# A change to a kernel

A Trainium2 kernel in raw Bass. Each change is traced through the code before it is run; then its result is given, and at the end why.

## The inputs

From the reference program:

~~~python
D_MODEL = 2048
BATCH = 1
SEQ = 256
DEPTH = 2
MIX_WIDTH = 2048
CONV_WIDTH = 1024
CONV_KERNEL = 31
MOBA_HEADS = 8
MOBA_HEAD_DIM = 128
MOBA_WIDTH = MOBA_HEADS * MOBA_HEAD_DIM
MOBA_BLOCK = 256
MOBA_TOPK = 3
MOBA_QCHUNK = 32
EVEN_IN = 3 * CONV_WIDTH + 4 * MOBA_WIDTH
DSA_HEADS = 16
DSA_HEAD_DIM = 128
DSA_WIDTH = DSA_HEADS * DSA_HEAD_DIM
Q_LORA = 512
KV_LORA = 256
IDX_HEADS = 16
IDX_DIM = 64
DSA_TOPK_MAX = 256
DSA_QCHUNK = 128
ODD_IN = Q_LORA + KV_LORA + IDX_DIM + IDX_HEADS + DSA_WIDTH
N_EVEN = (DEPTH + 1) // 2
N_ODD = DEPTH // 2
EPS = 1e-6
DEPTH_2 = 1
CHUNK = 64
GDN_HEAD_DIM = 128
GDN_WIDTH = D_MODEL // 2
GDN_HEADS = GDN_WIDTH // GDN_HEAD_DIM
SC_WIDTH = D_MODEL - GDN_WIDTH
GDN_CONV = 4
SC_CONV = 3
FFN_CONV = 3
N_MEM = 256
XATTN_HEADS = 4
XATTN_HEAD_DIM = D_MODEL // XATTN_HEADS
D_FF = ((8 * D_MODEL // 3 + 255) // 256) * 256
N_MIX_IN = 4 * GDN_WIDTH + 2 * GDN_HEADS + 3 * SC_WIDTH
_drawn_inputs = setup_inputs
def setup_inputs(seed=0):
    out = dict(first_inputs(seed))
    for name, value in second_inputs(seed + 1).items():
        if name != "x":
            out[name + "_2"] = value
    return out
def setup_inputs(seed=0):
    import zlib
    import numpy as np
    out = dict(_drawn_inputs(seed))
    spreads = {}
    factors = {'even_norm': 7.387,
     'even_b_glu': 8.0,
     'even_b_dw': 5.939,
     'even_conv_ln_g': 8.0,
     'even_conv_ln_b': 8.0,
     'even_b_pw': 6.928,
     'odd_norm': 4.069,
     'odd_q_norm': 5.566,
     'odd_kv_norm': 8.0,
     'odd_ik_ln_g': 5.506,
     'odd_ik_ln_b': 6.53,
     'mix_norm_2': 3.703,
     'gdn_out_norm_2': 34.821,
     'xattn_norm_2': 8.0,
     'mem_norm_2': 8.0,
     'ffn_norm_2': 21.149,
     'final_norm_2': 7.853}
    for name, (base, spread) in spreads.items():
        noise = np.random.default_rng([zlib.crc32(name.encode()), seed]).standard_normal(out[name].shape)
        drawn = base * np.exp(spread * noise) if base else spread * noise
        out[name] = jnp.asarray(drawn.astype(out[name].dtype))
    for name, factor in factors.items():
        out[name] = (out[name] * factor).astype(out[name].dtype)
    return out
~~~

## The kernel

This version passes the check below. Parts that the changes do not touch are left out, as marked.

~~~python
from contextlib import ExitStack, contextmanager
import numpy as np
import concourse.bass as bass
from concourse import mybir
F32 = mybir.dt.float32
F32R = mybir.dt.float32r
ACT = mybir.ActivationFunctionType
ALU = mybir.AluOpType
AX_X = mybir.AxisListType.X
P = 128
T = 256
TT = T // P
D = 2048
# ... lines 14 to 19 left out
HEADS = 8
MOBA_SCALE = DSA_SCALE = 128 ** -0.5
TAKEN = -3.0e38
DSA_HEADS = 16
# ... lines 24 to 28 left out
CHUNK = 64
# ... lines 30 to 32 left out
XT = D // XH // P
D_FF = 5632
FT = D_FF // P
A_ODD, A_X = HEADS, HEADS + DSA_HEADS
FFN_PARTS = [(0, 16), (16, 16), (32, 12)]
WIDE = 4 * P
V_AHEAD = 7
NORMS = ("even_norm", "odd_norm", "mix_norm", "x_norm", "mem_norm", "ffn_norm")
# ... lines 41 to 47 left out
    def __init__(self, name, units, kt, staged=False, wide=False):
        self.name, self.units, self.kt, self.staged, self.wide = name, units, kt, staged, wide
# ... lines 50 to 69 left out
        g.n0, g.s0, g.c0, g.d0, g.f0, g.w0 = n, st, c, paired, f, w
# ... lines 71 to 82 left out
        self.eng, self.sem, self.n, self.reg = eng, sem, 0, None
# ... lines 84 to 91 left out
        n0 = self.n
# ... lines 93 to 116 left out
        for name, src in table:
# ... lines 118 to 123 left out
class Steps:
    def __init__(self):
        self.count, self.place, self.order = {}, {}, []
# ... lines 127 to 138 left out
        both, first, second = (0, 1), (0,), (1,)
# ... lines 140 to 176 left out
        self.place[name, key] = (eng, self.count[eng])
        self.order.append((eng, name, key))
    def of(self, eng, first=0):
        return [(name, key) for e, name, key in self.order if e == eng][first:]
def build(nc, a, out):
    S = segments()
# ... lines 183 to 186 left out
    def place(name, shape, dt=F32, off=None):
        size = int(np.prod(shape[1:])) * (2 if dt == mybir.dt.bfloat16 else 4)
        if off is None:
            off, at[0] = at[0], (at[0] + size + 31) // 32 * 32
        assert base + off + size <= nc.sbuf_usable_end, (name, base + off + size - nc.sbuf_usable_end)
        return nc.alloc_sbuf_tensor_at(name, shape, dt, offset=base + off)
    KB = 1024
# ... lines 194 to 205 left out
    H_OFF = at[0]
    h_cat = place("h_cat", [P, KT, 2, T], F32R)
    h_hi, h_lo = h_cat[:, :, 0, :], h_cat[:, :, 1, :]
    stage = place("stage", [P, STG, PAD + T])
    prm = place("prm", [P, TABLES * P])
    ident = place("ident", [P, P])
# ... lines 212 to 217 left out
    tok_rstd = place("tok_rstd", [P, TT])
# ... lines 219 to 223 left out
    SCR = at[0]
    at[0] += 8 * KB + 256
    AR = at[0]
    xs = place("xs", [P, 2, TT, WIDE], off=SCR)
# ... lines 228 to 231 left out
    qe = place("qe", [P, HEADS, T], off=AR + 8 * KB)
# ... lines 233 to 236 left out
    bg = place("bg", [P, HEADS, T], off=AR + 32 * KB)
# ... lines 238 to 242 left out
    gate = place("gate", [P, DSA_HEADS, T], off=AR)
    qo = place("qo", [P, DSA_HEADS, T], off=AR + 16 * KB)
    ckv = place("ckv", [P, CKT, T], off=AR + 32 * KB)
    cq = place("cq", [P, QT, T], off=AR + 36 * KB)
    dbias = place("dbias", [P, TT, T], off=AR + 36 * KB)
    ik = place("ik", [P, T], off=AR + 40 * KB)
    iw = psq
# ... lines 250 to 256 stand in the diff
    cq_cat = place("cq_cat", [P, QT, 2, T], F32R, off=AR + 16 * KB)
    cq_hi, cq_lo = cq_cat[:, :, 0, :], cq_cat[:, :, 1, :]
    iq = place("iq", [P, 8, T], off=AR + 24 * KB)
    relu = place("relu", [P, 2, TT, T], off=SCR)
    isum = place("isum", [P, TT, T], off=SCR + 4 * KB)
    iwork = place("iwork", [P, TT, T], off=SCR + 6 * KB)
# ... lines 263 to 313 left out
    def p_slot(a_):
        return (a_ - A_ODD) % 3 if A_ODD <= a_ < A_X else a_ % 2
    def p_tile(a_):
        return p_third[:] if p_slot(a_) == 2 else pe_p[:, p_slot(a_)]
    ps = [nc.alloc_psum_tensor(f"ps{i}", [P, 512], F32) for i in range(8)]
    acc = ps[0:ACC]
# ... lines 320 to 327 stand in the diff
             "idx_ready", "relu_ready", "idx_added", "top_ready", "ql_ready", "ql_drained", "vd_ready", "vd_drained",
             "qkv_silu", "masks_ready", "state_zero", "gdn_pe", "gdn_act", "gdn_dve", "gdn_loaded",
             "mem_loaded", "mem_scaled", "ffn_silu", "ffn_prod", "act_ready",
             "act_chain", "dve_chain", "pool_chain"]
    sem = {n: nc.alloc_semaphore(n) for n in names}
# ... lines 333 to 345 left out
    H_GROUPS = {"conv": 0, "qe": 2, "ya": 4, "cq": 6, "cq_again": 7, "gate": 8, "gdn": 12, "xattn": 16}
# ... lines 347 to 349 left out
    def gate_tile(k):
        cat, first = gate_group(k // 4)
# ... lines 352 to 359 left out
    def emptied(g, units, add=0):
# ... lines 361 to 363 left out
    def gated_tile(g, jj):
        to, first = {"e_gt": (sig, 0), "e_gt1": (sig, 4), "e_bgate": (bg, 0), "e_agate": (ag, 0), "o_gate0": (gate, 0), "o_gate1": (gate, 8),
# ... lines 366 to 369 left out
    def chunk_src(g, c, k):
# ... lines 371 to 384 left out
        if g.name in start:
            w, col = start[g.name]
# ... lines 387 to 397 left out
    def wide_src(g, i, b):
# ... lines 399 to 401 left out
        w, col, t0 = where[g.name]
# ... lines 403 to 416 left out
    def load_rows(eng, row, loaded_):
        t, r, name, src = row
# ... lines 419 to 470 left out
    def _(pool):
# ... lines 472 to 483 left out
        for half in range(2):
# ... lines 485 to 500 left out
            load_uv(h)
        for s in range(DSA_HEADS - UKS):
# ... lines 503 to 509 stand in the diff
            v = mat[m][:, cols]
            if len(pattern) == 2:
# ... lines 512 to 514 left out
        first, second, both = slice(0, CHUNK), slice(CHUNK, P), slice(0, P)
# ... lines 516 to 535 left out
        pool.wait_ge(sem["h_ready"], H_GROUPS["gdn"] + 4)
# ... lines 537 to 554 left out
        pool.dma_start(gain_out[:], a["final_norm_2"].unsqueeze(0).to_broadcast([P, D])).then_inc(sem["gain_out_loaded"], 16)
# ... lines 556 to 563 left out
    assert S["x_out"].w0 % 2 == 0
    K_FIRST = S["g_out"].k0
    TURNS = {k: ((ps[6], ps[7], ps[2], ps[3]), 0, False) for k in (0, 1, 2, 5)}
    TURNS[4] = ((ps[0], ps[1], ps[6], ps[7]), K_FIRST, True)
    TURNS[3] = ((ps[0], ps[1], ps[6], ps[7]), 0, True)
    norm_at = {0: 0, 1: 1, 2: 2, 4: 3, 3: 4, 5: 5}
    scaled_at = {0: 0, 1: 1, 2: 2, 3: 3, 5: 4}
    HALVED = {1: 0, 2: 1, 5: 2}
    def turn_bank(norm, p):
        return TURNS[norm][0][p % 4]
    def turned_tiles(norm, p):
        return (p + TURNS[norm][1] // 2) % 8
    PRM_BANK = 4
# ... lines 577 to 583 left out
    def _(pe):
        mm = nc.tensor.matmul
        def unit(g, j, n, i=None, rhs=None, tiles_ready=None, norm=None, read=None):
            slot, m = n % WHL, width(g, j)
            k0 = n if i is None else n + WHL * i
            pe.wait_ge(*((sem["first_lo"], 1) if i is None and n == 0 else (sem["lo_ready"], k0 + 1)))
            if i is not None:
                pe.wait_ge(*emptied(g, n - g.n0 - ACC + 1, WHL * i))
            elif g.f0 + j >= ACC:
                before, at = seg_of_narrow[g.f0 + j - ACC]
                pe.wait_ge(*emptied(before, at + 1))
            cat = h_cat if rhs is None else rhs
            o = bank(g, n)
            for step in range(g.kt):
                k = step
                if tiles_ready is not None and k % 4 == 0:
                    pe.wait_ge(sem["h_ready"], tiles_ready + k // 4 + 1)
                if norm is not None:
                    k = (step + TURNS[norm][1]) % g.kt
                    if step % 2 == 0:
                        pe.wait_ge(sem["ht_ready"], 8 * norm_at[norm] + step // 2 + 1)
                    if norm == 0 and step == 8:
                        pe.wait_ge(sem["lo_ready"], 1)
                first, end = step == 0, step == g.kt - 1
                if g.paired:
                    mm(o[:, 0:2 * T], whi[slot][:, k, :], flat(cat[:, k]), start=first, stop=False)
                    ins = mm(o[:, T:2 * T], wlo[slot][:, k, :], cat[:, k, 0, :], start=False, stop=end)
                else:
# ... lines 612 to 618 stand in the diff
            ins.then_inc(sem["acc_ready"], 1)
        def seg(name, tiles_ready=None, rhs=None, also=None, norm=None, read=None):
            g = S[name]
            straight = g.units % 4 != 0 or g.name == "o_small" or also
            for j in range(g.units if straight else 4):
                unit(g, j, g.n0 + j, None, rhs, tiles_ready if j == 0 else None, norm if j == 0 else None,
# ... lines 625 to 631 left out
        def wide_unit(g, j, cat, tiles_ready, act0, parts=range(TT), tile=None):
# ... lines 633 to 635 left out
            for t in parts:
# ... lines 637 to 639 left out
                for kk in range(g.kq):
                    step = q * g.kq + kk
                    k = (step + g.k0) % g.kt
                    if c == 0 and t == 0:
                        if tiles_ready is not None and step % 4 == 0:
                            pe.wait_ge(sem["h_ready"], tiles_ready + step // 4 + 1)
                        if act0 is not None and k % 2 == 0:
                            pe.wait_ge(sem["act_ready"], act0 + k // 2 + 1)
                    first, end = step == 0, step == g.kt - 1
                    hi, lo = quarter(whi[slot], g, kk), quarter(wlo[slot], g, kk)
# ... lines 650 to 653 left out
                if q == 3 and t == 0:
                    ins.then_inc(sem["row_ready"], 1)
            if t == TT - 1:
                ins.then_inc(sem["acc_ready"], 1)
        def wide_seg(name, cat=None, tiles_ready=None, act0=None, first=0, norm=None, rows_apart=False, tile=None):
            g = S[name]
            if rows_apart:
                for j in range(first, g.units - 4):
# ... lines 662 to 667 stand in the diff
                wide_unit(g, j, h_cat if cat is None else cat, tiles_ready, act0, tile=tile)
                if norm is not None and j >= 12:
                    turn(norm, 2 * (j - 12))
                    turn(norm, 2 * (j - 12) + 1)
        def turn(norm, p):
            n = 8 * norm_at[norm] + p
            b, o = turned_tiles(norm, p), turn_bank(norm, p)
            c, half = b // 2, b % 2
            if norm == 4:
                pe.wait_ge(sem["mem_scaled"], 2)
            else:
                pe.wait_ge(sem["scaled_dve"], 4 * scaled_at[norm] + c + 1)
                pe.wait_ge(sem["scaled_act"], 4 * scaled_at[norm] + c + 1)
            if p >= 4:
                pe.wait_ge(sem["ht_ready"], n - 3)
            for kk in range(2):
                k = 2 * b + kk
                for t in range(TT):
# ... lines 686 to 712 stand in the diff
        def turn_rows(t, o):
            r = COL["rows", t]
            return nc.tensor.transpose(o[:, 0:r], rows[0:r, t, :], ident[0:r, 0:r])
# ... lines 716 to 723 left out
        nc.tensor.transpose(ps[1][:, 0:GAIN], rows[0:GAIN, 0, :], ident[0:GAIN, 0:GAIN]).then_inc(sem["rows_turned"], 1)
# ... lines 725 to 749 left out
        def e_heads_beside(u0):
            def also(j):
                u_ = u0 + j
                if u_ == 1:
                    pe.wait_ge(sem["quarter_clear"], 1)
# ... lines 755 to 761 left out
                if 4 <= u_ < 4 + HEADS:
                    h = u_ - 4
                    pe.wait_ge(sem["pt_ready"], h + 1)
                    if h >= 2:
                        pe.wait_ge(sem["o_drained"], h - 1)
                    e_values(h, h).then_inc(sem["o_ready"], 1)
                if u_ == 10:
                    pe.wait_ge(sem["conv_total"], 1)
                    pe.wait_ge(sem["masked"], HEADS - 1)
                    mm(ps[2][:, 0:T], ones[:], xsq[:], start=True, stop=True).then_inc(sem["conv_mean"], 1)
                if u_ == 12:
                    pe.wait_ge(sem["conv_total"], 2)
                    pe.wait_ge(sem["masked"], HEADS)
                    mm(ps[3][:, 0:T], ones[:], xsq[:], start=True, stop=True).then_inc(sem["conv_var"], 1)
            return also
# ... lines 777 to 783 stand in the diff
            if j == 0:
                pe.wait_ge(sem["cq_sq"], 1)
# ... lines 786 to 831 left out
        for s in range(DSA_HEADS + 4):
# ... lines 833 to 865 left out
            if 4 <= s:
# ... lines 867 to 869 left out
                pe.wait_ge(sem["o_drained"], a_ - 1)
# ... lines 871 to 874 left out
            if s + V_AHEAD < DSA_HEADS:
                values(s + V_AHEAD)
            if s == DSA_HEADS:
# ... lines 878 to 884 stand in the diff
        A, B, C = (lambda hh: ps[2 + hh]), (lambda hh: ps[4 + hh]), (lambda hh: ps[6 + hh])
        def four(o, lhs, rhs, hh=None):
# ... lines 887 to 889 left out
        def turn4(o, src):
# ... lines 891 to 1039 left out
        pe.wait_ge(sem["ht_ready"], 8 * norm_at[4] + 6)
        seg("x_k", norm=4)
        wide_seg("x_v", norm=3)
        pe.wait_ge(sem["ht_ready"], 8 * norm_at[3] + 6)
# ... lines 1044 to 1074 left out
        def head_values(h):
            a_ = A_X + h
            pe.wait_ge(sem["pt_ready"], a_ + 1)
            pe.wait_ge(sem["o_drained"], a_)
            x_values(h, a_).then_inc(sem["o_ready"], 1)
        def heads_beside(j):
            for h in range(XH - 1):
                if j == XT * h + 4:
                    if h == 0:
                        pe.wait_ge(sem["emptied"], 2 * (S["x_v"].w0 + 4))
# ... lines 1085 to 1089 left out
        seg("x_q", norm=3, also=heads_beside, read="tiles_read")
        x_out = S["x_out"]
        pe.wait_ge(sem["masked"], A_X + 3)
        wide_unit(x_out, 0, h_cat, H_GROUPS["xattn"], None)
        head_scores(3)
# ... lines 1095 to 1101 stand in the diff
            wide_seg(f"f_down{p}", cat=act_cat, act0=BODY0[p], rows_apart=p == 2)
    @block.scalar
    def _(act):
        af = nc.scalar.activation
# ... lines 1106 to 1109 left out
        st = {"split": 1, "drained": 0, "squared": 0}
        def split(g, j, n, i=None):
            slot, m, kn = n % WHL, width(g, j), (n if i is None else n + 4 * i)
            c = g.c0 + (n - g.n0) // g.per_chunk
            act.wait_ge(loaded[c % RING], 16 * loads_to[c] + (0 if i is None else 16 * i))
            if i is not None or n >= WHL:
                act.wait_ge(sem["acc_ready"], kn - WHL + 1)
            if g.wide:
                size = g.kq * WIDE
                u0 = ((n - g.n0) % 2) * size
                af(flat(whi[slot])[:, 0:size], flat(ring[c % RING])[:, u0:u0 + size], ACT.Copy).then_inc(sem["hi_ready"], 1)
                return
            u0 = ((n - g.n0) % g.per_chunk) * P
            af(whi[slot][:, 0:g.kt, 0:m], chunk(c % RING, g)[:, :, u0:u0 + m], ACT.Copy).then_inc(sem["hi_ready"], 1)
        def drain(g, n, i=None):
# ... lines 1125 to 1129 left out
            src = bank(g, n)[:, T:2 * T] if g.paired else bank(g, n)[:, 0:T]
            at_j = bass.ds(jj, 1)
            if g.gated:
                if g.name == "e_bgate":
                    act.wait_ge(sem["conv_tap"], 2 * TAPS * (j // 2 + 1))
                ins = af(gated_tile(g, jj), src, ACT.Copy)
            elif g.staged:
                s, ks = g.s0 + j, g.s0 + j + (0 if i is None else 4 * i)
                act.wait_ge(sem["posted"], ks - STG + 1)
                ins = af(stage[:, s % STG, PAD:PAD + T], src, ACT.Copy)
            elif g.name in ("e_k", "e_q"):
# ... lines 1141 to 1147 stand in the diff
                elif j < QT + CKT:
                    ins = af(ckv[:, j - QT, :], src, ACT.Copy)
                elif j == 6:
                    ins = af(ik[:], src, ACT.Copy)
# ... lines 1152 to 1167 left out
            ins.then_inc(sem["drained"], 1)
# ... lines 1169 to 1182 left out
        def col(name, j=0):
            return prm[:, bass.ds(j + COL[name], 1)]
        def split_to(n1):
            for n in range(st["split"], n1):
                g, j = seg_of_unit[n]
                split(g, j, n)
            st["split"] = max(st["split"], n1)
# ... lines 1190 to 1222 left out
                act.wait_ge(sem["row_ready"], g.w0 + c + 1)
# ... lines 1224 to 1243 left out
        def wide_seg(name, beside):
            g = S[name]
            for j in range(g.units):
                split_to(g.n0 + j + 1)
                drain_to(g.n0 + j + 1 - LAG)
                if j >= 7 and j % 4 == 3:
                    beside(j // 4 - 1)
        def table_for_roots():
            af(root[:, 0, :], root[:, 0, :], ACT.Sqrt)
        def deviation(count, which=0):
            act.wait_ge(sem["totalled"], count)
            af(root[:, which, :], root[:, which, :], ACT.Sqrt, bias=eps[:], scale=1.0 / D).then_inc(sem["std_ready"], 1)
        def scaled(k, source, c, count=1):
            if c >= 2:
                act.wait_ge(sem["turned"], 8 * norm_at[k] + 2 * c - 2)
            af(xs[:, c % 2, 1, :], source, ACT.Copy, scale=tok_rstd[:, 1:2]).then_inc(sem["scaled_act"], count)
        def row_of(source, c):
            return source[:, 1, c * WIDE:(c + 1) * WIDE]
        def square_row(g, t):
            act.wait_ge(sem["emptied"], 2 * (g.w0 + 3) + t + 1)
            square(x[:, t, 3 * WIDE:], 0, t, 3)
# ... lines 1265 to 1285 stand in the diff
        def hi(k, p):
            act.wait_ge(sem["turned"], 8 * norm_at[k] + p + 1)
            b = turned_tiles(k, p)
            for kk in range(2):
                ins = af(h_hi[:, 2 * b + kk, :], turn_bank(k, p)[:, kk * T:(kk + 1) * T], ACT.Copy,
                         scale=col(NORMS[k], 2 * b + kk))
            ins.then_inc(sem["ht_hi"], 1)
# ... lines 1293 to 1307 left out
        def h_round(group0, groups, source, ready, tile0=0):
            for q in range(groups):
                ready(q)
                af(h_hi[:, tile0 + 4 * q:tile0 + 4 * q + 4], source(q), ACT.Copy).then_inc(sem["hhi_ready"], 1)
# ... lines 1312 to 1329 left out
        wide_seg("e_v", v_drain)
        section("e_bgate", 3)
        v_drain(1)
        def exp_step(a_):
            act.wait_ge(sem["max_ready"], a_ + 1)
            for qt in range(TT):
                v, k = p_tile(a_)[:, qt, :], p_slot(a_)
                ins = af(v, v, ACT.Exp, bias=small[:, k, qt:qt + 1], accum_out=small[:, k, 2 + qt:3 + qt])
            ins.then_inc(sem["exp_done"], 1)
        def pt_step(a_, pt, src, used, h):
            act.wait_ge(sem["pt_turned"], a_ + 1)
            if h >= 2:
                act.wait_ge(used, h - 1)
            af(pt[:, a_ % 2].rearrange("p a t -> p (a t)"), src[:], ACT.Copy).then_inc(sem["pt_ready"], 1)
# ... lines 1344 to 1354 stand in the diff
                    af(csq[:], conv[:], ACT.Square).then_inc(sem["conv_sq"], 1)
                if u_ == 15:
                    act.wait_ge(sem["conv_var"], 1)
                    af(rstd[:], ps[3][:, 0:T], ACT.Sqrt, bias=eps[:], scale=1.0 / CW).then_inc(sem["conv_std"], 1)
# ... lines 1359 to 1361 left out
        agate, pw, e_out = S["e_agate"], S["e_pw"], S["e_out"]
        split_to(pw.n0 + 1)
        drain_to(agate.n0 + 6)
        act.wait_ge(sem["conv_normed"], 1)
        for c in range(CT):
            af(conv[:, c, :], conv[:, c, :], ACT.Silu, bias=col("cln_b", c), scale=col("cln_g", c)).then_inc(sem["conv_silu"], 1)
        drain_to(agate.n0 + 7)
        functions_to("e_agate", 6)
        def conv_round(q):
            act.wait_ge(sem["agate_read"], q + 1)
            h_round(H_GROUPS["conv"] + q, 1, lambda _: conv[:, 4 * q:4 * q + 4],
                    lambda _: act.wait_ge(sem["conv_silu"], 4 * q + 4), 4 * q)
        def qe_round(q):
            if q == 0:
                act.wait_ge(sem["acc_ready"], agate.n0 + 8)
                act.wait_ge(sem["o_drained"], HEADS)
# ... lines 1378 to 1413 left out
                af(cq_hi[:], cq[:], ACT.Copy).then_inc(sem["hhi_ready"], 1)
# ... lines 1415 to 1429 left out
        act.wait_ge(sem["tiles_read"], 1)
# ... lines 1431 to 1444 left out
        def gate_round(q):
            act.wait_ge(sem["o_drained"], A_ODD + 4 * q + 4)
# ... lines 1447 to 1450 left out
            cat, first = gate_group(q)
            af(cat[:, first:first + 4, 0], gate[:, 4 * q:4 * q + 4], ACT.Copy).then_inc(sem["hhi_ready"], 1)
        for s in range(DSA_HEADS + 3):
            if s < DSA_HEADS:
                act.wait_ge(sem["ql_ready"], s + 1)
                if s >= 2:
                    act.wait_ge(sem["scores_ready"], A_ODD + s - 1)
                af(qlat[:, s % 2].rearrange("p a t -> p (a t)"), ql_bank(s)[:], ACT.Copy).then_inc(sem["ql_drained"], 1)
            if 1 <= s <= DSA_HEADS:
                exp_step(A_ODD + s - 1)
            if 3 <= s:
                pt_step(A_ODD + s - 3, pe_pt, ps[4], sem["o_ready"], A_ODD + s - 3)
# ... lines 1463 to 1472 left out
        wide_seg("o_out", mix_squares)
        drain_to(S["g_qkv"].n0)
        table_for_roots()
        square_row(S["o_out"], 0)
        act.wait_ge(sem["gained"], 7)
# ... lines 1478 to 1484 stand in the diff
        root_of(1, "totalled", 3, "std_ready")
        root_of(1, "totalled", 4, "std_ready", 1)
        halved_rows(2, 4, S["o_out"], [row_of(x, c) for c in range(3)] + [last_row])
# ... lines 1488 to 1579 left out
            af(h_hi[:, CT + 4 * q:CT + 4 * q + 4], ysc[:, 4 * q:4 * q + 4], ACT.Copy).then_inc(sem["hhi_ready"], 1)
# ... lines 1581 to 1593 left out
            af(h_hi[:, 4 * q:4 * q + 4], qkv[:, 4 * q:4 * q + 4], ACT.Copy).then_inc(sem["hhi_ready"], 1)
# ... lines 1595 to 1643 left out
                act.wait_ge(sem["tiles_read"], 3 + q + 1)
            else:
                act.wait_ge(sem["acc_ready"], S["x_q"].n0 + 16)
            act.wait_ge(sem["o_drained"], A_X + q + 1)
            af(h_hi[:, 4 * q:4 * q + 4], xk[:, 4 * q:4 * q + 4], ACT.Copy).then_inc(sem["hhi_ready"], 1)
# ... lines 1649 to 1697 left out
    def _(dve):
        ch = Chain(dve, sem["dve_chain"])
        tt, stt = nc.vector.tensor_tensor, nc.vector.scalar_tensor_tensor
        st = {"split": 1, "posted": 0}
        def col(name, j=0):
            return prm[:, bass.ds(j + COL[name], 1)]
# ... lines 1704 to 1731 left out
        def post(g, n, i=None):
# ... lines 1733 to 1736 left out
            at_j = bass.ds(jj % (2 * XT) if g.name == "x_q" else jj, 1)
            dve.wait_ge(sem["drained"], g.f0 + jj + 1)
# ... lines 1739 to 1772 left out
        def split_to(n1):
            for n in range(st["split"], n1):
                g, j = seg_of_unit[n]
                split(g, j, n)
            st["split"] = max(st["split"], n1)
# ... lines 1778 to 1805 left out
                    dve.wait_ge(sem["row_ready"], g.w0 + c + 1)
# ... lines 1807 to 1815 left out
        def wide_seg(name, beside, rows_apart=False):
            g = S[name]
            for j in range(g.units):
                if rows_apart and j == g.units - 1:
                    split_to(g.n0 + g.units)
                if j >= 7 and j % 4 == 3:
                    beside(j // 4 - 1)
                split_to(g.n0 + j + 1)
                post_to(g.n0 + j + 1 - LAG)
# ... lines 1825 to 1830 left out
        def lo(k, p):
            dve.wait_ge(sem["ht_hi"], 8 * norm_at[k] + p + 1)
# ... lines 1833 to 1836 left out
            ins.then_inc(sem["ht_ready"], 1)
        def scaled(k, source, c):
            if c >= 2:
                dve.wait_ge(sem["turned"], 8 * norm_at[k] + 2 * c - 2)
            nc.vector.tensor_scalar(xs[:, c % 2, 0, :], source[:, 0, c * WIDE:(c + 1) * WIDE], tok_rstd[:, 0:1], None,
                                    ALU.mult).then_inc(sem["scaled_dve"], 1)
        def first_rest(half):
            k = slice(8 * half, 8 * half + 8)
            dve.wait_ge(sem["first_hi"], half + 1)
            tt(wlo[0][:, k, :], chunk(0, order[0])[:, k, 0:P], whi[0][:, k, :].bitcast(F32), ALU.subtract)\
                .then_inc(sem["lo_ready" if half else "first_lo"], 1)
        def add_row(g, t):
            if t == 0:
                dve.wait_ge(sem["row_ready"], g.w0 + 4)
            else:
                dve.wait_ge(sem["acc_ready"], g.n0 + 16)
            v = x[:, t, 3 * WIDE:]
            tt(v, v, pair(g, 3)[t][:], ALU.add).then_inc(sem["emptied"], 1)
        def total_of(t, squared, which=0):
            dve.wait_ge(sem["squared"], squared)
            return nc.vector.tensor_reduce(root[:, which, t:t + 1], part[:, which, t], AX_X, ALU.add)
# ... lines 1858 to 1885 stand in the diff
                lo(k, 2 * c - 4), lo(k, 2 * c - 3)
                scaled(k, source, c)
            if k == 0:
                dve.wait_ge(sem["rows_turned"], 2)
                copy_params(range(1))
                split_to(2)
            for b in range(4, 8):
                lo(k, b)
        def norm(k, source, roots):
            total(SQUARES[k]).then_inc(sem["totalled"], 1)
            inverse(roots, tok_rstd).then_inc(sem["rstd_ready"], 1)
            dve.wait_ge(sem["rstd_ready"], roots)
            turned_rows(k, source)
        def h_rest(group0, q, source, tile0=0):
            dve.wait_ge(sem["hhi_ready"], group0 + q + 1)
            t = slice(tile0 + 4 * q, tile0 + 4 * q + 4)
            tt(h_lo[:, t], source, h_hi[:, t].bitcast(F32),
               ALU.subtract).then_inc(sem["h_ready"], 1)
# ... lines 1904 to 1927 left out
        def conv_taps(first, per_unit, from_unit=0):
# ... lines 1929 to 1939 left out
                        dve.wait_ge(sem["conv_tap"], n - 1)
                        ins = stt(o, win, w, o, ALU.mult, ALU.add)
                    ins.then_inc(sem["conv_tap"], 1)
# ... lines 1943 to 1954 left out
        def mask_step(a_, bias, scale, bank_=None):
# ... lines 1956 to 1958 left out
            src = (ps[2 + a_ % 2] if bank_ is None else bank_)[:]
# ... lines 1960 to 1967 left out
        def scale_step(a_):
            dve.wait_ge(sem["exp_done"], a_ + 1)
            k = p_slot(a_)
            ch.link(nc.vector.reciprocal(small[:, k, 4:6], small[:, k, 2:4]))
            tt(p_tile(a_), p_tile(a_), small[:, k, 4:6].unsqueeze(2).to_broadcast([P, TT, T]),
               ALU.mult).then_inc(sem["p_ready"], 1)
        def channel_sum(tiles):
            nc.vector.tensor_reduce(xsq[:], tiles[:].rearrange("p c t -> p t c"), AX_X, ALU.add).then_inc(sem["conv_total"], 1)
        def e_heads_beside(u0):
            taps = conv_taps(220, 7)
            def also(i, b):
                u_ = u0 + 4 * i + b
                if u_ == 0:
# ... lines 1981 to 1983 left out
                    ins.then_inc(sem["quarter_clear"], 1)
                if u_ < 4:
                    taps(0, b)
                if u_ == 9:
                    dve.wait_ge(sem["conv_tap"], TAPS * CT)
# ... lines 1989 to 2000 stand in the diff
                    channel_sum(csq)
                if u_ == 13:
                    dve.wait_ge(sem["conv_mean"], 1)
                    ch.link(nc.vector.tensor_scalar(psq[:], ps[2][:, 0:T], 1.0 / CW, None, ALU.mult))
                    mean = psq[:].unsqueeze(1).to_broadcast([P, CT, T])
                    tt(conv[:], conv[:], mean, ALU.subtract).then_inc(sem["conv_centred"], 1)
                if u_ == 15:
                    dve.wait_ge(sem["conv_std"], 1)
                    ch.link(nc.vector.reciprocal(rstd[:], rstd[:]))
                    dve.wait_ge(sem["conv_centred"], 1)
                    tt(conv[:], conv[:], rstd[:].unsqueeze(1).to_broadcast([P, CT, T]), ALU.mult)\
                        .then_inc(sem["conv_normed"], 1)
# ... lines 2013 to 2015 left out
        pw, e_out = S["e_pw"], S["e_out"]
# ... lines 2017 to 2057 left out
                dve.wait_ge(sem["hhi_ready"], H_GROUPS["cq"] + 1)
                tt(cq_lo[:], cq[:], cq_hi[:].bitcast(F32), ALU.subtract).then_inc(sem["h_ready"], 1)
# ... lines 2060 to 2098 left out
        dve.wait_ge(sem["hhi_ready"], H_GROUPS["cq_again"] + 1)
        tt(h_lo[:, 0:QT], cq[:], h_hi[:, 0:QT].bitcast(F32), ALU.subtract).then_inc(sem["h_ready"], 1)
# ... lines 2101 to 2104 left out
        def gate_rest(q):
            dve.wait_ge(sem["hhi_ready"], H_GROUPS["gate"] + q + 1)
            cat, first = gate_group(q)
            hi_, lo_ = cat[:, first:first + 4, 0], cat[:, first:first + 4, 1]
            tt(lo_, gate[:, 4 * q:4 * q + 4], hi_.bitcast(F32), ALU.subtract).then_inc(sem["h_ready"], 1)
# ... lines 2110 to 2113 left out
        for s in range(DSA_HEADS + 4):
# ... lines 2115 to 2118 left out
            if 4 <= s:
                h = s - 4
                dve.wait_ge(sem["o_ready"], A_ODD + h + 1)
                tt(gate[:, h, :], gate[:, h, :], O_BANKS[h % 2][:, 0:T], ALU.mult).then_inc(sem["o_drained"], 1)
            if s >= 10 and s % 2 == 0 and s < 18:
                split_to(S["o_out"].n0 + (s - 8) // 2)
# ... lines 2125 to 2133 stand in the diff
        def two_norms(t, squared, totalled, std, rstd, count):
            one, root1 = tok_rstd1[:, t:t + 1], root[:, 1, t:t + 1]
            total_of(t, squared).then_inc(sem[totalled], 1)
# ... lines 2137 to 2141 left out
            ch.link(inverse_of(t, std, count + 1, tok_rstd, 1))
            tt(tok_rstd[:, t:t + 1], tok_rstd[:, t:t + 1], one, ALU.mult).then_inc(sem[rstd], 1)
            dve.wait_ge(sem[rstd], count + 1)
        last = x[:, 1, 3 * WIDE:]
        add_row(S["o_out"], 0)
# ... lines 2147 to 2163 stand in the diff
        all4 = lambda m: m[:].unsqueeze(1).to_broadcast([P, 4, P])
        b4 = lambda bank_: bank_[:].rearrange("p (h c) -> p h c", h=4)
# ... lines 2166 to 2297 left out
        dve.wait_ge(sem["scaled_act"], 4 * 3)
# ... lines 2299 to 2304 left out
        dve.wait_ge(sem["ht_ready"], 8 * 3)
# ... lines 2306 to 2316 left out
            dve.wait_ge(sem["hhi_ready"], H_GROUPS["gdn"] + q + 1)
            k = slice(CT + 4 * q, CT + 4 * q + 4)
            tt(h_lo[:, k], ysc[:, 4 * q:4 * q + 4], h_hi[:, k].bitcast(F32), ALU.subtract).then_inc(sem["h_ready"], 1)
# ... lines 2320 to 2334 left out
            dve.wait_ge(sem["hhi_ready"], H_GROUPS["gdn"] + q + 3)
            k = slice(4 * q, 4 * q + 4)
            tt(h_lo[:, k], qkv[:, k], h_hi[:, k].bitcast(F32), ALU.subtract).then_inc(sem["h_ready"], 1)
# ... lines 2338 to 2374 left out
            ins.then_inc(sem["o_drained"], 1)
# ... lines 2376 to 2412 left out
                        dve.wait_ge(sem["gain_out_loaded"], 16)
# ... lines 2414 to 2426 left out
        total_of(0, SQUARES[6] - 1).then_inc(sem["half_totalled"], 1)
        inverse_of(0, "half_std", 5, tok_rstd).then_inc(sem["half_rstd"], 1)
        dve.wait_ge(sem["half_rstd"], 5)
# ... lines 2430 to 2459 left out
~~~

## The check

Each version is built for the chip and then run in the instruction-level simulator with its race detector on. The run must end, and the outputs must be finite and agree with the reference within bounds. A version can fail by a data race, a semaphore race, a deadlock, NaN or inf, wrong values, a read of memory that it has not written, or a refusal by the build. The simulator fills memory that was never written with NaN and refuses most reads of bytes that still belong to an earlier tile. The race detector takes semaphore waits and drains, with what follows from them, as order. Queue order serves between TensorE's matmuls and transposes, except in the row-tile case below; on another engine it does not order a compute instruction's write after an earlier compute instruction's read, whatever the distance. It also counts as data races, when nothing orders them, two engines on one PSUM bank and 32-partition quadrant, reads included; two matmuls from different row tiles of one tiling mode into one bank and quadrant; and two Pool instructions in which different Q7 cores both read or both write the same 16 partitions, the cores being counted from each operand's start partition. A wait on an engine's compute instruction covers its earlier compute instructions. Most reads of SBUF or PSUM bytes last written under another tensor's name are refused, padding included.

## Change 1, to the kernel above

~~~diff
--- before.py
+++ after.py
@@ -250,7 +250,7 @@
     ikt = xsq
     osq = place("osq", [P, 6, T], off=SCR)
     orq = place("orq", [P, 2, T], off=SCR + 6 * KB)
-    gain1 = place("gain1", [P, D], off=H_OFF + 20 * KB)
+    gain1 = place("gain1", [P, D], off=AR)
     gate_cat = place("gate_cat", [P, 8, 2, T], F32R, off=AR + 16 * KB)
     last_row = stage[:, 0:2, PAD:]
     iwt = place("iwt", [P, TT, IDX_HEADS], off=SCR + 8 * KB + 64)
@@ -320,8 +320,8 @@
     names = ["params_loaded", "tables_loaded", "tables_turned", "x_loaded00", "x_loaded01", "x_loaded10", "x_loaded11", "gain_loaded", "first_loaded", "first_hi", "first_lo", "consts_ready", "rows_turned", "params_ready",
              "hi_ready", "lo_ready", "acc_ready", "drained", "summed", "gated", "posted",
              "row_ready", "emptied", "squared", "gained", "totalled", "std_ready", "rstd_ready", "scaled_dve", "scaled_act", "turned",
-             "scaled_one", "half_totalled", "half_std", "half_rstd", "ht_hi", "ht_ready", "tiles_read", "agate_read", "hhi_ready", "h_ready", "x_normed", "gain1_loaded", "gain_out_loaded",
-             "conv_tap", "quarter_clear", "conv_total", "conv_mean", "conv_centred", "conv_sq", "conv_var", "conv_std", "conv_normed", "conv_silu",
+             "scaled_one", "turned_half", "half_hi", "half_ready", "half_totalled", "half_std", "half_rstd", "ht_hi", "ht_ready", "tiles_read", "agate_read", "hhi_ready", "h_ready", "x_normed", "gain1_loaded", "gain_out_loaded",
+             "conv_tap", "quarter_clear", "bg_ready", "conv_total", "conv_mean", "conv_centred", "conv_sq", "conv_var", "conv_std", "conv_normed", "conv_silu",
              "scores_ready", "masked", "max_ready", "exp_done", "p_ready", "pt_turned", "pt_ready",
              "o_ready", "o_drained", "out_scaled_dve", "out_scaled_act", "stored",
              "cq_sq", "cq_stat", "cq_std", "cq_normed", "ik_sq", "ik_var", "ik_std", "ckv_normed", "iw_turned", "iw_ready",
@@ -503,7 +503,7 @@
             load_uk(s + UKS)
             if s + UVS + V_AHEAD < DSA_HEADS:
                 load_uv(s + UVS + V_AHEAD)
-        pool.wait_ge(sem["o_drained"], A_ODD + DSA_HEADS)
+        pool.wait_ge(sem["h_ready"], H_GROUPS["gate"] + 4)
         pool.dma_start(gain1[:], a["final_norm"].unsqueeze(0).to_broadcast([P, D])).then_inc(sem["gain1_loaded"], 16)
         pool.wait_ge(sem["ht_ready"], 8 * 3)
         def select(m, cols, pattern, base_, mult, fill=0.0, op=ALU.is_ge):
@@ -612,7 +612,7 @@
                     mm(o[:m, 0:T], whi[slot][:, k, 0:m], cat[:, k, 0, :], start=first, stop=False)
                     mm(o[:m, 0:T], whi[slot][:, k, 0:m], cat[:, k, 1, :], start=False, stop=False)
                     ins = mm(o[:m, 0:T], wlo[slot][:, k, 0:m], cat[:, k, 0, :], start=False, stop=end)
-                if norm is not None and step % 2 == 1 and step // 2 + 4 < 8 and not TURNS[norm][2]:
+                if norm is not None and step % 2 == 1 and step // 2 + 4 < 8 and not TURNS[norm][2] and norm not in HALVED:
                     turn(norm, step // 2 + 4)
                 if read is not None and k % 4 == 3 and not end:
                     ins.then_inc(sem[read], 1)
@@ -662,6 +662,8 @@
                     wide_unit(g, j, h_cat if cat is None else cat, tiles_ready, act0, tile=tile)
                 for t in range(TT):
                     for j in range(g.units - 4, g.units):
+                        if norm is not None and t and j == g.units - 2:
+                            turn_ahead(norm)
                         wide_unit(g, j, h_cat if cat is None else cat, tiles_ready, act0, (t,), tile=tile)
                 return
             for j in range(first, g.units):
@@ -686,27 +688,26 @@
                     rows_ = memin[:, t, k * P:(k + 1) * P] if norm == 4 else xs[:, c % 2, t, (2 * half + kk) * P:(2 * half + kk + 1) * P]
                     ins = nc.tensor.transpose(o[:, kk * T + t * P:kk * T + (t + 1) * P], rows_, ident[:])
             ins.then_inc(sem["turned"], 1)
-        def turn_half(norm, p, t):
-            b, o = turned_tiles(norm, p), turn_bank(norm, p)
-            c, half = b // 2, b % 2
-            if t == 0:
+        def turn_quarter(norm, c):
+            o = TURNS[norm][0][c]
+            for i in range(4):
+                ins = nc.tensor.transpose(o[:, i * P:(i + 1) * P], xs[:, c % 2, c // 2, i * P:(i + 1) * P], ident[:])
+            return ins
+        def turn_ahead(norm):
+            for c in range(4):
                 pe.wait_ge(sem["scaled_dve"], 4 * scaled_at[norm] + c + 1)
-            elif c == 0:
-                pe.wait_ge(sem["scaled_one"], HALVED[norm] + 1)
-            else:
-                pe.wait_ge(sem["scaled_act"], 4 * scaled_at[norm] + c + 1)
-            for kk in range(2):
-                ins = nc.tensor.transpose(o[:, kk * T + t * P:kk * T + (t + 1) * P],
-                                          xs[:, c % 2, t, (2 * half + kk) * P:(2 * half + kk + 1) * P], ident[:])
-            return ins
+                turn_quarter(norm, c).then_inc(sem["turned_half"], 1)
         def turn_first(norm):
             if norm in HALVED:
-                for p in range(4):
-                    turn_half(norm, p, 0)
-                for n in range({1: 4, 2: 8, 5: 4}[norm]):
+                for n in range({1: 6, 2: 10, 5: 6}[norm]):
                     mm(ps[n % 2][:, 0:T], ident[:], causal[:, 0, :], start=True, stop=True)
-                for p in range(4):
-                    turn_half(norm, p, 1).then_inc(sem["turned"], 1)
+                for c in range(4):
+                    if c % 2:
+                        pe.wait_ge(sem["scaled_act"], 4 * scaled_at[norm] + c + 1)
+                    else:
+                        pe.wait_ge(sem["scaled_one"], 2 * HALVED[norm] + c // 2 + 1)
+                    pe.wait_ge(sem["half_ready"], 4 * HALVED[norm] + c + 1)
+                    turn_quarter(norm, c).then_inc(sem["turned"], 2)
                 return
             for b in range(4):
                 turn(norm, b)
@@ -777,7 +778,7 @@
         seg("e_bgate", also=e_heads_beside(0))
         seg("e_agate", also=e_heads_beside(8), read="agate_read")
         seg("e_pw", tiles_ready=H_GROUPS["conv"])
-        wide_seg("e_out", tiles_ready=H_GROUPS["qe"], rows_apart=True)
+        wide_seg("e_out", tiles_ready=H_GROUPS["qe"], rows_apart=True, norm=1)
         turn_first(1)
         seg("o_small", norm=1)
         def key_beside(j):
@@ -878,7 +879,7 @@
                 pe.wait_ge(sem["masked"], A_ODD + DSA_HEADS)
             if s in (DSA_HEADS, DSA_HEADS + 2, DSA_HEADS + 3):
                 wide_unit(S["o_out"], max(s - DSA_HEADS - 1, 0), None, H_GROUPS["gate"], None, tile=gate_tile)
-        wide_seg("o_out", tiles_ready=H_GROUPS["gate"], first=3, tile=gate_tile, rows_apart=True)
+        wide_seg("o_out", tiles_ready=H_GROUPS["gate"], first=3, tile=gate_tile, rows_apart=True, norm=2)
         turn_first(2)
         seg("g_qkv", norm=2)
         tr = nc.tensor.transpose
@@ -1095,7 +1096,7 @@
         wide_unit(x_out, 1, h_cat, H_GROUPS["xattn"], None)
         head_turn(3)
         head_values(3)
-        wide_seg("x_out", tiles_ready=H_GROUPS["xattn"], first=2, rows_apart=True)
+        wide_seg("x_out", tiles_ready=H_GROUPS["xattn"], first=2, rows_apart=True, norm=5)
         turn_first(5)
         for p in range(3):
             seg(f"f_up{p}", norm=5 if p == 0 else None)
@@ -1141,7 +1142,7 @@
                 ins = af({"e_k": ke, "e_q": qe}[g.name][:, at_j, :].rearrange("p a t -> p (a t)"), src, ACT.Copy)
             elif g.name == "e_bgate":
                 act.wait_ge(sem["conv_tap"], 2 * TAPS * (j // 2 + 1))
-                ins = af(bg[:, at_j, :].rearrange("p a t -> p (a t)"), src, ACT.Silu)
+                ins = af(bg[:, at_j, :].rearrange("p a t -> p (a t)"), src, ACT.Copy)
             elif g.name == "o_small":
                 if j < QT:
                     ins = af(cq[:, j, :], src, ACT.Copy)
@@ -1265,21 +1266,38 @@
         def root_of(t, totalled, count, std, which=0):
             act.wait_ge(sem[totalled], count)
             af(root[:, which, t:t + 1], root[:, which, t:t + 1], ACT.Sqrt, bias=eps[:], scale=1.0 / D).then_inc(sem[std], 1)
+        def hi_ahead(k, g):
+            act.wait_ge(sem["row_ready"], g.w0 + 4)
+            for c in range(4):
+                act.wait_ge(sem["turned_half"], 4 * HALVED[k] + c + 1)
+                for i in range(4):
+                    ins = af(h_hi[:, 4 * c + i, 0:P], TURNS[k][0][c][:, i * P:(i + 1) * P], ACT.Copy,
+                             scale=col(NORMS[k], 4 * c + i))
+                ins.then_inc(sem["half_hi"], 1)
+        def hi_rest(k, p):
+            act.wait_ge(sem["turned"], 8 * norm_at[k] + 2 * (p // 2) + 2)
+            for kk in range(2):
+                i = 2 * (p % 2) + kk
+                ins = af(h_hi[:, 2 * p + kk, P:2 * P], TURNS[k][0][p // 2][:, i * P:(i + 1) * P], ACT.Copy,
+                         scale=col(NORMS[k], 2 * p + kk))
+            ins.then_inc(sem["ht_hi"], 1)
         def halved_rows(k, roots, free, sources):
             act.wait_ge(sem["rstd_ready"], roots)
-            for c in range(5):
-                if 1 <= c < 4:
-                    scaled(k, sources[c], c, 2 if c == 1 else 1)
+            for c in (1, 3):
+                act.wait_ge(sem["turned_half"], 4 * HALVED[k] + c + 1)
+                af(xs[:, 1, c // 2, :], sources[c], ACT.Copy, scale=tok_rstd[:, 1:2]).then_inc(sem["scaled_act"], 2)
                 if c == 1:
                     act.wait_ge(sem["acc_ready"], free.n0 + free.units)
-                if c >= 1:
-                    hi(k, 2 * c - 2), hi(k, 2 * c - 1)
+                for p in (0, 1) if c == 1 else range(2, 8):
+                    hi_rest(k, p)
         def halved_norm(k, roots, halves, g, then):
             drain_to(S[then].n0)
             table_for_roots()
             square_row(g, 0)
             root_of(0, "half_totalled", halves, "half_std")
-            split_to(S[then].n0 + 3)
+            split_to(S[then].n0 + 1)
+            hi_ahead(k, g)
+            split_to(S[then].n0 + 2)
             square_row(g, 1)
             root_of(1, "totalled", roots, "std_ready")
             halved_rows(k, roots, g, [row_of(x, c) for c in range(4)])
@@ -1344,11 +1362,15 @@
         def e_heads_beside(u0):
             def also(i, b):
                 u_ = u0 + 4 * i + b
-                if 4 <= u_ < 4 + HEADS:
-                    exp_step(u_ - 4)
                 if 6 <= u_ < 6 + HEADS:
                     h = u_ - 6
                     pt_step(h, pe_pt, ps[4 + h % 2], sem["o_ready"], h)
+                if 5 <= u_ < 5 + HEADS and u_ % 2:
+                    h = u_ - 5
+                    act.wait_ge(sem["drained"], S["e_bgate"].f0 + h + 2)
+                    af(bg[:, h:h + 2, :], bg[:, h:h + 2, :], ACT.Silu).then_inc(sem["bg_ready"], 1)
+                if 4 <= u_ < 4 + HEADS:
+                    exp_step(u_ - 4)
                 if u_ == 14:
                     act.wait_ge(sem["conv_centred"], 1)
                     act.wait_ge(sem["o_ready"], HEADS)
@@ -1478,7 +1500,9 @@
         square(x[:, 0, 3 * WIDE:], 1, 0, 3)
         root_of(0, "half_totalled", 2, "half_std")
         root_of(0, "half_totalled", 3, "half_std", 1)
-        split_to(S["g_qkv"].n0 + 3)
+        split_to(S["g_qkv"].n0 + 1)
+        hi_ahead(2, S["o_out"])
+        split_to(S["g_qkv"].n0 + 2)
         square_row(S["o_out"], 1)
         act.wait_ge(sem["gained"], 8)
         square(last_row, 1, 1, 3)
@@ -1858,28 +1882,46 @@
         def inverse_of(t, std, count, rstd, which=0):
             dve.wait_ge(sem[std], count)
             return nc.vector.reciprocal(rstd[:, t:t + 1], root[:, which, t:t + 1])
-        def one_scaled(k, source):
-            nc.vector.tensor_scalar(xs[:, 0, 1, :], source[:, 1, 0:WIDE], tok_rstd[:, 1:2], None, ALU.mult)\
-                .then_inc(sem["scaled_one"], 1)
+        def first_half(k, then):
+            for c in range(4):
+                nc.vector.tensor_scalar(xs[:, c % 2, c // 2, :], x[:, 0, c * WIDE:(c + 1) * WIDE], tok_rstd[:, 0:1], None,
+                                        ALU.mult).then_inc(sem["scaled_dve"], 1)
+            split_to(S[then].n0 + 1)
+            for c in range(4):
+                dve.wait_ge(sem["half_hi"], 4 * HALVED[k] + c + 1)
+                for i in range(4):
+                    ins = stt(h_lo[:, 4 * c + i, 0:P], TURNS[k][0][c][:, i * P:(i + 1) * P], col(NORMS[k], 4 * c + i),
+                              h_hi[:, 4 * c + i, 0:P].bitcast(F32), ALU.mult, ALU.subtract)
+                ins.then_inc(sem["half_ready"], 1)
+        def second_half(k):
+            for p in range(8):
+                dve.wait_ge(sem["ht_hi"], 8 * norm_at[k] + p + 1)
+                for kk in range(2):
+                    i = 2 * (p % 2) + kk
+                    ins = stt(h_lo[:, 2 * p + kk, P:2 * P], TURNS[k][0][p // 2][:, i * P:(i + 1) * P],
+                              col(NORMS[k], 2 * p + kk), h_hi[:, 2 * p + kk, P:2 * P].bitcast(F32), ALU.mult, ALU.subtract)
+                ins.then_inc(sem["ht_ready"], 1)
+        def two_scaled(k):
+            for c in (0, 2):
+                dve.wait_ge(sem["turned_half"], 4 * HALVED[k] + c + 1)
+                nc.vector.tensor_scalar(xs[:, 0, c // 2, :], x[:, 1, c * WIDE:(c + 1) * WIDE], tok_rstd[:, 1:2], None,
+                                        ALU.mult).then_inc(sem["scaled_one"], 1)
         def halved_norm(k, roots, halves, g, then):
             post_to(S[then].n0)
             add_row(g, 0)
             total_of(0, SQUARES[k] - 1).then_inc(sem["half_totalled"], 1)
             inverse_of(0, "half_std", halves, tok_rstd).then_inc(sem["half_rstd"], 1)
             dve.wait_ge(sem["half_rstd"], halves)
-            scaled(k, x, 0)
-            scaled(k, x, 1)
-            split_to(S[then].n0 + 2)
+            first_half(k, then)
             add_row(g, 1)
             total_of(1, SQUARES[k]).then_inc(sem["totalled"], 1)
             inverse_of(1, "std_ready", roots, tok_rstd).then_inc(sem["rstd_ready"], 1)
             dve.wait_ge(sem["rstd_ready"], roots)
-            one_scaled(k, x)
-            turned_rows(k, x)
+            two_scaled(k)
+            second_half(k)
         def turned_rows(k, source):
-            if k not in HALVED:
-                scaled(k, source, 0)
-                scaled(k, source, 1)
+            scaled(k, source, 0)
+            scaled(k, source, 1)
             for c in (2, 3):
                 if k == 0:
                     first_rest(c - 2)
@@ -1989,12 +2031,11 @@
                     channel_sum(conv)
                 if 4 <= u_ < 4 + HEADS:
                     mask_step(u_ - 4, causal, MOBA_SCALE)
-                if 5 <= u_ < 5 + HEADS:
-                    scale_step(u_ - 5)
+                    scale_step(u_ - 4)
                 if 7 <= u_ < 7 + HEADS:
                     h = u_ - 7
                     dve.wait_ge(sem["o_ready"], h + 1)
-                    dve.wait_ge(sem["drained"], S["e_bgate"].f0 + h + 1)
+                    dve.wait_ge(sem["bg_ready"], h // 2 + 1)
                     tt(qe[:, h, :], ps[6 + h % 2][:, 0:T], bg[:, h, :], ALU.mult).then_inc(sem["o_drained"], 1)
                 if u_ == 14:
                     dve.wait_ge(sem["conv_sq"], 1)
@@ -2125,9 +2166,10 @@
             if s in (11, 15, 18):
                 gate_rest((s - 11) // 3)
         gate_rest(3)
-        dve.wait_ge(sem["gain1_loaded"], 16)
         def o_step(c):
             add(S["o_out"], c)
+            if c == 0:
+                dve.wait_ge(sem["gain1_loaded"], 16)
             gain(gain1, c, SQUARES[1] + 4 * c, 0)
         wide_seg("o_out", o_step, rows_apart=True)
         post_to(S["g_qkv"].n0)
@@ -2147,17 +2189,15 @@
         dve.wait_ge(sem["squared"], SQUARES[2] - 3)
         tt(x[:, 0, 3 * WIDE:], x[:, 0, 3 * WIDE:], gain1[:, 3 * WIDE:], ALU.mult).then_inc(sem["gained"], 1)
         two_norms(0, SQUARES[2] - 2, "half_totalled", "half_std", "half_rstd", 2)
-        scaled(2, x, 0)
-        scaled(2, x, 1)
-        split_to(S["g_qkv"].n0 + 2)
+        first_half(2, "g_qkv")
         add_row(S["o_out"], 1)
         dve.wait_ge(sem["emptied"], 2 * S["o_out"].w0 + 8)
         two = lambda v: v.rearrange("p (a t) -> p a t", a=2)
         tt(last_row, two(last), two(gain1[:, 3 * WIDE:]), ALU.mult).then_inc(sem["gained"], 1)
         two_norms(1, SQUARES[2], "totalled", "std_ready", "rstd_ready", 3)
-        one_scaled(2, x)
+        two_scaled(2)
         ch.link(tt(last, last, gain1[:, 3 * WIDE:], ALU.mult))
-        turned_rows(2, x)
+        second_half(2)
         seg("g_qkv", links=12)
         A, B, C = (lambda hh: ps[2 + hh]), (lambda hh: ps[4 + hh]), (lambda hh: ps[6 + hh])
         t3 = lambda name, n=TT: sm[name][:].rearrange("p (t h) -> p t h", t=n)
~~~

### Trace

1. Hunks in order.
- `gain1` (8 KB a partition) moves from `H_OFF + 20 KB` to `AR`, over `gate` heads 0..7.
- New semaphores `turned_half`, `half_hi`, `half_ready`, `bg_ready`.
- The Pool load of `gain1` waits on `h_ready >= 12` instead of `o_drained >= 24`.
- `unit` issues no `turn` for halved norms 1, 2, 5.
- PE `wide_seg` calls `turn_ahead` before the unit `j == units - 2` of row t=1.
- `turn_quarter`, `turn_ahead` and a new `turn_first`: one bank of (ps6, ps7, ps2, ps3) per quarter, source `xs[:, c % 2, c // 2]`.
- `norm=1, 2, 5` passed to `e_out`, `o_out`, `x_out`.
- The `e_bgate` branch of `drain` becomes Copy; Silu on `bg` moves to `e_heads_beside`.
- ACT: `hi_ahead`, `hi_rest`, new `halved_rows`, shorter `split_to`.
- DVE: `first_half`, `second_half`, `two_scaled`; `scale_step` one unit earlier; `bg_ready` wait; the `gain1_loaded` wait moves into `o_step`.

2. Does `gain1` overwrite `gate` too early? `h_ready >= 8 + 4` is reached by `gate_rest(3)`. That DVE instruction follows all of DVE's `gate` multiplies. Each `gate_rest(q)` waited on `hhi_ready`, which covers ACT's read in `gate_round(q)`. PE reads `gate_cat` at `AR + 16 KB` or `h_cat`, outside the 8 KB. The readers `gain(gain1, 0, ...)` and the later `tt` follow `gain1_loaded >= 16`. The DMA writes all bytes under the new name. Closed.

3. Semaphore totals per halved norm. `scaled_dve`: 4. `scaled_act`: 2 + 2 = 4, equal to the old 2 + 1 + 1. `turned`: 4 × 2 = 8. `ht_hi` and `ht_ready`: 8 each. `scaled_one`: 2, awaited as `2*HALVED + c//2 + 1`. For norm 2, c=1 waits `scaled_act >= 10`, met by the jump 8→10; c=3 waits 12. `hi_rest(2, 7)` waits `turned >= 16 + 8 = 24`, the last quarter. All agree with `8 * norm_at`.

4. Does `xs` hold the right quarter? Row 0: c=0..3 go to slots (0,0), (1,0), (0,1), (1,1), all distinct. Row 1 reuses the same slots: DVE writes (0,0), (0,1), ACT writes (1,0), (1,1). Each write waits `turned_half >= 4*HALVED + c + 1`, so PE has read row 0's quarter c. PE's second `turn_quarter` waits `scaled_one` or `scaled_act`. Tile `4c + i` in `hi_ahead` equals `2p + kk` in `hi_rest` with c = p//2, i = 2(p%2)+kk: p=5, kk=1 gives tile 11, c=2, i=3. Indices hold.

5. PSUM bank c, two engines at once? Order for row 0: PE write, `turned_half`, ACT read, `half_hi`, DVE read, `half_ready`, PE rewrite. For row 1, p=0 and p=1 both use bank c=0.
- ACT `hi_rest(k, 0)` reads ps6 columns 0:256 and increments `ht_hi` to 8n+1.
- ACT then runs `hi_rest(k, 1)` at once: it waits `turned >= 8n + 2`, already met, and reads ps6 columns 256:512.
- DVE `second_half` p=0 waits only `ht_hi >= 8n + 1` and reads ps6 columns 0:256.

In the old code `turn_bank(k, p)` gave consecutive p different banks. Here ACT's p=1 and DVE's p=0 share ps6 on all four quadrants. The Trainium skill, "PSUM — Partial Sum Buffer", states that a ScalarE read with a VectorE read of one bank and quadrant collides even on disjoint columns, and the check counts reads.

6. Does another wait order the pair? DVE before ACT: `hi_rest(k, 1)` has no wait on `ht_ready`, so no. ACT before DVE: list DVE's waits ahead of p=0. From `rstd_ready` on they are `rstd_ready`, `turned_half` twice in `two_scaled`, and `ht_hi >= 8n+1`. For k=1 nothing else stands between `two_scaled(k)` and `second_half(k)`. None follows ACT's p=1. For p=2 (bank c=1, ps7) DVE waits `ht_hi >= 8n+3`, while ACT's p=3 also reads ps7. The same holds for p=4/5 on ps2 and p=6/7 on ps3. For norm 1: DVE waits `ht_hi >= 9` and reads ps6; ACT's instruction that raises `ht_hi` to 10 reads ps6 unordered with it. The gap is on the printed lines, for every halved norm.

7. Could the run stop before that point? The `bg` path. The printed `drain` tests `if g.gated` first and names `e_bgate` there with a Copy into `gated_tile`; where the old Silu for gated tiles is applied is left out, so a double Silu cannot be judged from the lines. The new Silu runs at u_=5, 7, 9, 11 for h=0, 2, 4, 6, four increments. DVE at u_=7, h=0 waits `bg_ready >= 1`; at u_=14, h=7 waits 4. ACT's wait on `drained >= f0 + h + 2` is on its own counter: at u_=11 it needs 8 drains of `e_bgate`. Whether these precede the step depends on `LAG` and ACT's `seg`, which are left out.

8. `scale_step(u_ - 4)` now follows `mask_step` directly and waits `exp_done >= a+1`. ACT's `exp_step(u_ - 4)` now comes after `pt_step(u_ - 6)`, which needs `pt_turned >= h+1` and `o_ready >= h-1` for h = u_-6. These come from earlier heads whose `p_ready` DVE has already raised. PE's `e_values(h)` at its u_ = h+4 waits `pt_ready`, given at ACT's u_ = h+6; this offset stood before. No cycle shows in the printed part.

9. Cycle at `turn_ahead`? PE waits `scaled_dve` before row 1's unit 14. DVE's chain: `add_row(g, 0)` needs `row_ready >= w0+4`, raised at the end of row 0, earlier on PE. ACT's `drain_to`, `square_row(g, 0)` and `root_of` need only row 0. Then DVE `split_to(n0+1)` needs ACT's split of unit `n0`, which waits `acc_ready >= n0 - WHL + 1`. With WHL=4 that is the unit `units - 4` at t=1, issued before `turn_ahead`. `hi_ahead` follows. ACT's `split_to(n0+2)` needs unit `units - 3`. `turn_first` needs `half_ready`, which needs only `half_hi`. WHL's value is left out; with a smaller one the waits are met by units that need only `scaled_dve`. No cycle.

10. `hi_ahead` writes `h_hi[:, :, 0:P]` while PE still runs row 1. It waits `row_ready >= w0+4`, so row 0's matmuls are complete. Row 1 should read columns P:2P only; the matmul lines of `wide_unit` are left out. Whether `pair(g, 3)` occupies any of ps6, ps7, ps2, ps3 during `turn_ahead` is also left out.

11. Operands: each `stt` has one PSUM tensor, a pointer scalar and one SBUF tensor, all from partition 0, the same form of one PSUM input. Transposes write fp32, 128 columns each, four in one 2 KiB bank without accumulation. Legal. Four more semaphores, no SBUF growth.

12. Weighing. The fault that the printed lines establish is steps 5 and 6: ACT's `hi_rest(k, p+1)` and DVE's `second_half` trip p read the same PSUM bank with no wait between them, first at norm 1 on ps6. The lack of order holds on every schedule; it could be hidden only by ordering from lines left out, and none is printed between the two. Possible but unshown faults rank below: a self-wait on `drained` in step 7, a bank clash in step 10. The forecast is a data race, a PSUM bank conflict between ScalarE and VectorE.

Verdict before the run: it fails with a data race (chance of passing: 14 in 100).

### Result

The version failed with a data race.

~~~text
PsumBankConflict: PSUM bank conflict (core 0): DVE READ(ps6) and the earlier Activation READ(ps6) both use PSUM bank 6, partitions 0-31, and nothing orders them: the earlier instruction is Activation instruction #263 and engine DVE is only synchronized with Activation instructions through #261.
Prior Instruction I-13134 : ACT Activation out=[dt.float32r@h_cat_54_set+1664:[[8192, 128], [1, 128]]] in=[dt.float32@ps6_set+384:[[512, 128], [1, 128]], 0, dt.float32@prm_56_set+67:[[1024, 128], [1, 1]], 0] func=ActivationFunctionType.Copy  update:S[ht_hi]++1
Current Instruction I-16388 : DVE TensorScalarPtr wait:S[ht_hi]>=9 out=[dt.float32r@h_cat_54_set+384:[[8192, 128], [1, 128]]] in=[dt.float32@ps6_set:[[512, 128], [1, 128]], dt.float32@prm_56_set+64:[[1024, 128], [1, 1]], dt.float32@h_cat_54_set+128:[[8192, 128], [1, 128]]] op0=AluOpType.mult reverse0=False op1=AluOpType.subtract reverse1=False apply_transpose=False is_tensor_scalar_addr=False is_scalar_tensor_tensor=True is_tensor_tensor_scan=False negate_second_output=False 
~~~

## Trying a fix

Steps 5 and 6 found this: DVE's `ht_hi>=9` in `second_half(1)` covers ACT through #261, while #263, reading `ps6` at +384 for `h_cat` +1664 (tile 3), belongs to `hi_rest(1, 1)`. Each DVE wait must count both ACT trips on its bank.

~~~diff
--- before.py
+++ after.py
@@ -1896,5 +1896,5 @@
         def second_half(k):
             for p in range(8):
-                dve.wait_ge(sem["ht_hi"], 8 * norm_at[k] + p + 1)
+                dve.wait_ge(sem["ht_hi"], 8 * norm_at[k] + 2 * (p // 2) + 2)
                 for kk in range(2):
                     i = 2 * (p % 2) + kk
~~~

Both DVE trips on a bank now wait for 2, 4, 6 or 8 counts past the norm's base, so ACT has left that bank in norms 1, 2 and 5. ACT's `hi_rest` never waits on `ht_ready`, so no cycle arises, and the total stays 8. The remaining risk is a fault in norm 2 or 5, such as `gain1` at `AR` or a bank shared with left-out lines, which the first race hid. Chance of passing: 82 in 100.

The patched version passed the check.

The run confirms the added order in norms 1, 2 and 5 under the simulator; the patched version was not run on a chip. The patch cures the fault and gives up only the overlap of DVE's even trip with ACT's odd trip on one bank. "Each DVE wait must count both ACT trips on its bank" is too strong: ACT could instead wait on `ht_ready` before each odd trip in `hi_rest`.

## Why change 1 failed

The rule comes from the check and from the Trainium skill, "PSUM — Partial Sum Buffer": two engines may not use one bank and quadrant unordered, reads included. Before the change, `turn_bank` took `p % 4`, so consecutive trips used different banks, and `turn` waited `ht_ready >= n - 3` before a bank was rewritten. By that page a run on a chip goes wrong when the reads overlap: status 1004 and mostly wrong data (not run).

The trace in hindsight. Steps 5 and 6 decided it, and they hold when recounted.

Step 2 assumed where `gate_group` points, and step 9 guessed WHL=4. Steps 7 and 10 rested on left-out lines and said so.

The trace established no second fault, and the run showed none. The patched version keeps the `bg` path, `gain1` at `AR`, `turn_ahead` and `hi_ahead` unchanged. So the doubts over a self-wait on `drained`, a double Silu and a clash with `pair(g, 3)` are settled for the simulator's check only.

To carry over. When a change regroups PSUM tiles so that consecutive trips of a pipeline over two engines, here ACT then DVE, map to one bank and quadrant (`p // 2` in place of `p % 4`), check that the first engine's next trip is ordered, either way round, against the second engine's current trip. Disjoint columns and read-only access do not remove the conflict.
